# A change to a kernel

A Trainium2 kernel in raw Bass. Each change is traced through the code before it is run; then its result is given, and at the end why.

## The inputs

From the reference program:

~~~python
D_MODEL = 2048
BATCH = 1
SEQ = 256
DEPTH = 1
MIX_WIDTH = D_MODEL
RWKV_WIDTH = MIX_WIDTH // 2
RWKV_HEAD_DIM = 64
RWKV_HEADS = RWKV_WIDTH // RWKV_HEAD_DIM
DECAY_LORA = max(32, int(round(1.8 * RWKV_WIDTH ** 0.5 / 32)) * 32)
AAA_LORA = max(32, int(round(1.8 * RWKV_WIDTH ** 0.5 / 32)) * 32)
GATE_LORA = max(32, int(round(0.6 * RWKV_WIDTH ** 0.8 / 32)) * 32)
RWKV_COLS = 3 * RWKV_WIDTH + DECAY_LORA + AAA_LORA + GATE_LORA
DIFF_WIDTH = MIX_WIDTH - RWKV_WIDTH
DIFF_HEAD_DIM = 64
DIFF_V_DIM = 2 * DIFF_HEAD_DIM
DIFF_HEADS = DIFF_WIDTH // DIFF_V_DIM
DIFF_COLS = 3 * DIFF_WIDTH
IN_COLS = RWKV_COLS + DIFF_COLS
D_FF = 4 * D_MODEL
ROPE_THETA = 10000.0
Q_BLOCK = 128
LN_EPS = 1e-5
RWKV_GN_EPS = 64e-5
SUBLN_EPS = 1e-5
DEEPNORM_ALPHA = (2 * DEPTH) ** 0.25
DEEPNORM_BETA = (8 * DEPTH) ** -0.25
kernel_name = "hymba_rwkv7_diffattn_deepnorm"
~~~

The reference program's inputs, by name, type and shape:

~~~text
x: float32 [1, 256, 2048]
positions: int32 [1, 256]
w_in: float32 [1, 2048, 6432]
mu_shift: float32 [1, 3360]
rwkv_w0: float32 [1, 1024]
rwkv_w_up: float32 [1, 64, 1024]
rwkv_a0: float32 [1, 1024]
rwkv_a_up: float32 [1, 64, 1024]
rwkv_g_up: float32 [1, 160, 1024]
rwkv_k_k: float32 [1, 1024]
rwkv_k_a: float32 [1, 1024]
rwkv_r_k: float32 [1, 16, 64]
rwkv_gn_gain: float32 [1, 1024]
rwkv_gn_bias: float32 [1, 1024]
diff_lambda_q1: float32 [1, 64]
diff_lambda_k1: float32 [1, 64]
diff_lambda_q2: float32 [1, 64]
diff_lambda_k2: float32 [1, 64]
diff_subln_gain: float32 [1, 128]
w_out: float32 [1, 2048, 2048]
ln1_gain: float32 [1, 2048]
ln1_bias: float32 [1, 2048]
w_ff1: float32 [1, 2048, 8192]
w_ff2: float32 [1, 8192, 2048]
ln2_gain: float32 [1, 2048]
ln2_bias: float32 [1, 2048]
~~~

## The kernel

This version passes the check below. Parts that the changes do not touch are left out, as marked.

~~~python
import math
from contextlib import ExitStack
import numpy as np
import concourse.bass as bass
from concourse import mybir
ALU = mybir.AluOpType
ACT = mybir.ActivationFunctionType
F32 = mybir.dt.float32
F32R = mybir.dt.float32r
I32 = mybir.dt.int32
AX_X = mybir.AxisListType.X
P = 128
D = 2048
S = 256
TT_ = S // P
DFF = 4 * D
RW = D // 2
HD = 64
NB = RW // P
DH = 8
KT = D // P
C = 64
NC = S // C
LORA_W, LORA_A, LORA_G = 64, 64, 160
RCOLS = 3 * RW + LORA_W + LORA_A + LORA_G
# ... lines 26 to 31 left out
SLAB = 2048
G_LORA, N_LORA = 0, 3
G_MIX = G_LORA + N_LORA
N_QK = 8
N_MIX = 3 * RW // 256 + N_QK
PER = 5
G_VD = G_MIX + 2 * N_MIX
G_OUT = G_VD + 8
G_FF1 = G_OUT + KT
N_FF1 = DFF // 256
G_FF2 = G_FF1 + 2 * N_FF1
G_END = G_FF2 + DFF // P
NST, NHL = 4, 2
# ... lines 45 to 49 left out
C_SU, C_IU, C_ID, C_BD = 0, P, 2 * P, 3 * P
C_CSU, C_CIU, C_CID = 4 * P, 4 * P + C, 4 * P + 2 * C
C_SMALL = 4 * P + 3 * C
# ... lines 53 to 58 left out
def shape_constants():
    p, q = np.arange(P)[:, None], np.arange(P)[None, :]
    same = p // C == q // C
    out = np.zeros((P, C_ALL), np.float32)
    out[:, C_SU:C_SU + P] = same & (p < q)
    out[:, C_IU:C_IU + P] = same & (p <= q)
    out[:, C_ID:C_ID + P] = p == q
    out[:, C_BD:C_BD + P] = same
    r, e = p % C, np.arange(C)[None, :]
    out[:, C_CSU:C_CSU + C] = r < e
    out[:, C_CIU:C_CIU + C] = r <= e
    out[:, C_CID:C_CID + C] = r == e
    for n in range(6):
        m = 1 << n
        lower = (r // (2 * m) == e // (2 * m)) & (r // m % 2 == 1) & (e // m % 2 == 0)
        upper = (r // (2 * m) == e // (2 * m)) & (r // m % 2 == 0) & (e // m % 2 == 1)
        out[:, C_LEV + n * C:C_LEV + (n + 1) * C] = lower if n == 0 else lower | (r == e)
        if n == 0:
            out[:, C_LEV + 6 * C:C_LEV + 7 * C] = upper
    causal = np.where(q > p, NEG, 0.0)
    out[:, C_ATT:C_ATT + P] = causal
    out[:, C_ATT + 2 * P:C_ATT + 3 * P] = causal
    out[:C, C_SUMW + 14] = 1.0
    out[C:, C_SUMW + 15] = 1.0
    out[:, C_SUMW + 30 + 7] = 1.0
    for b in range(NB):
        at = C_SEL + b * P
        out[2 * b, at:at + C] = 1.0
        out[2 * b + 1, at + C:at + P] = 1.0
        out[b, at + NB * P:at + NB * P + P] = 1.0
    return out
def build(nc, t):
    ctx = ExitStack()
    with ctx:
        BASE, SL_BYTES = 16512, 8192
        SMALL = BASE + 25 * SL_BYTES
        def at(name, slot, shape, dtype=F32, byte=0):
            return nc.alloc_sbuf_tensor_at(name, shape, dtype, offset=BASE + slot * SL_BYTES + byte)
        def small(name, col, shape, dtype=F32):
            return nc.alloc_sbuf_tensor_at(name, shape, dtype, offset=SMALL + 4 * col)
        def sem(name):
            return ctx.enter_context(nc.semaphore(name))
        stage = [at(f"stage{i}", i, [P, SLAB]) for i in range(NST)]
        whi = [at(f"whi{i}", 4 + i, [P, SLAB], F32R) for i in range(NHL)]
        wlo = [at(f"wlo{i}", 6 + i, [P, SLAB], F32R) for i in range(NHL)]
        acthi = at("acthi", 8, [P, KT, S], F32R)
        actlo = at("actlo", 10, [P, KT, S], F32R)
# ... lines 106 to 124 left out
        yt = at("yt", 12, [P, KT, S])
# ... lines 126 to 148 left out
        gm = [at("gm0", 20, [P, NB, P]), at("gm1", 20, [P, NB, P], byte=4096), at("gm2", 11, [P, NB, P], byte=4096)]
# ... lines 150 to 152 left out
        ginv = at("ginv", 21, [2 * NB, S], byte=4096)
        sumg = at("sumg", 21, [P, 32], byte=5120)
        yf = at("yf", 20, [P, NB, S])
# ... lines 156 to 173 stand in the diff
        sums = small("sums", 1960, [P, 2, 4])
        coef = small("coef", 1968, [P, 2, 4])
        lam = small("lam", 1976, [P, 4])
        stats = [small("stats0", 1984, [P, 4, 6]), small("stats1", 1944, [P, 4, 6])]
        moments = [small("moments0", 2008, [P, 4]), small("moments1", 1968, [P, 4])]
        ps = ctx.enter_context(nc.psum_tensor("ps", [P, 8, 512], F32))
        s_stage = [sem(f"stage_loaded{i}") for i in range(NST)]
        s_hi, s_lo, s_used = sem("hi_ready"), sem("lo_ready"), sem("slab_used")
        s_free, s_mix = sem("acc_free"), sem("mix_scaled")
        s_x = [sem(f"x_loaded{i}") for i in range(4)]
        s_xhi, s_xlo = sem("act_hi_ready"), sem("act_lo_ready")
        s_cst, s_pos, s_attc, s_levc, s_gup = (
            sem("consts_loaded"), sem("positions_loaded"), sem("attention_consts_loaded"),
# ... lines 187 to 193 stand in the diff
        s_ang, s_sin, s_tab = sem("angle_step"), sem("sines_ready"), sem("rotary_tables_ready")
        s_rotc, s_rotm, s_rotd = sem("rot_copied"), sem("rot_multiplied"), sem("rotary_done")
        s_sq, s_ss, s_nrm = sem("kk_squares"), sem("kk_sums"), sem("kk_norms")
# ... lines 197 to 219 left out
            sem("norm_windows_loaded"), sem("sum_windows_loaded"), sem("head_rows_loaded"), sem("norm_rows_loaded"), sem("out_sums_read"),
            sem("heads_spread"), sem("gn_inverses"), sem("gn_spread"))
        s_mean, s_cen, s_gsq, s_var, s_sd, s_gn, s_gate, s_yg = (
# ... lines 223 to 233 stand in the diff
            return vec[:, v + n:v + n + 1]
        def vcol(v, blk):
            return vec[:, bass.ds(blk + v, 1)]
        def over(ap, n):
            return ap.unsqueeze(1).broadcast_to([ap.shape[0], n, ap.shape[1]])
        def f(ap):
            return ap.bitcast(F32)
        SU, IU, ID = cst[:, C_SU:C_SU + P], cst[:, C_IU:C_IU + P], cst[:, C_ID:C_ID + P]
# ... lines 242 to 254 left out
        READ = 6
# ... lines 256 to 259 left out
        def head_at(n, part):
            h, r = divmod(n - part, HEAD_STEPS)
            return h if r == 0 and 0 <= h < DH else None
        def updates(n):
            return sum(lev not in (0, READ) for lev, _ in STEPS[:n + 1])
# ... lines 265 to 274 stand in the diff
        def _(sp):
            def slab(n, k, src):
                if not (isinstance(n, int) and n < NST):
                    sp.wait_ge(s_lo, n - (NST - 1))
                sp.dma_start(stage[k % NST][:, :], src).then_inc(s_stage[k % NST], 16)
            def slabs(base, first, last, src):
                with sp.Fori(first, last) as i:
                    for k in range(4):
                        slab(i * 4 + (base + k), base + k, src[bass.ds(i * 4 + k, 1), :, :])
            def x_piece(j):
                sp.dma_start(xstage[:, 4 * j:4 * j + 4, :], t["xT"][:, 4 * j:4 * j + 4, :]).then_inc(s_x[j], 16)
            x_piece(0)
            slab(0, 0, t["w_in"][0])
            for j in range(1, 4):
# ... lines 289 to 294 stand in the diff
            sp.dma_start(cst[:, :], t["consts"][:, 0:C_SMALL]).then_inc(s_cst, 16)
            slab(3, 3, t["w_in"][3])
            sp.dma_start(posi[:, :], t["positions"].partition_broadcast(P)).then_inc(s_pos, 16)
            slabs(4, 0, (G_OUT - 4) // 4, t["w_in"][4:, :, :])
            for g in range(G_OUT // 4 * 4, G_OUT):
                slab(g, g, t["w_in"][g])
            sp.wait_ge(s_lo, G_OUT)
            sp.dma_start(amask[:, :], t["consts"][:, C_ATT:C_ATT + 3 * P]).then_inc(s_attc, 16)
            for j in range(4):
                sp.dma_start(lamv[:, j, :], t["lam"][j:j + 1, :].partition_broadcast(P)).then_inc(s_attc, 16)
# ... lines 305 to 308 left out
            sp.dma_start(sumw[:, :], t["consts"][:, C_SUMW:C_SUMW + 48]).then_inc(s_sumw, 16)
            sp.wait_ge(s_kb, 2)
            sp.dma_start(sel16[:, :, :], t["consts"][0:2 * NB, C_SEL:C_SEL + NB * P]
                         .rearrange("p (h q) -> p h q", q=P)).then_inc(s_sel16, 16)
            sp.dma_start(sumg[:, :], t["consts"][:, C_SUMW:C_SUMW + 32]).then_inc(s_sumg, 16)
            sp.wait_ge(s_sp, 2 * (NC - 1))
            sp.dma_start(gup[:, :, :], t["g_up"]).then_inc(s_gup, 16)
            sp.wait_ge(s_ydn, 4)
            for g in range(G_OUT, G_OUT + 4):
# ... lines 318 to 335 stand in the diff
            def mm(out, lhsT, rhs, start=True, stop=True):
                return pe.matmul(out, lhsT, rhs, start=start, stop=stop, skip_group_check=True)
            def halves_ready(g):
                pe.wait_ge(s_hi, g + 1)
                pe.wait_ge(s_lo, g + 1)
            def chunk(b0, g, k0, width=256, slabs=2, ready=None):
                kts = SLAB // width
                for s in range(slabs):
                    w = (k0 + s) % NHL
                    halves_ready(g + s)
                    for j in range(kts):
                        k = s * kts + j
                        if ready and k % 4 == 0:
                            pe.wait_ge(ready[0], ready[1] + k // 4)
                        for fb in range(width // P):
                            acc = ps[:, b0 + fb, 0:S]
                            cols = slice(j * width + fb * P, j * width + fb * P + P)
                            mm(acc, whi[w][:, cols], acthi[:, k, :], start=(k == 0), stop=False)
# ... lines 354 to 374 stand in the diff
            chunk(2, 2, 2, width=128, slabs=1)
            pe.wait_ge(s_cst, 16)
# ... lines 377 to 379 left out
            for a in range(TT_):
                for q in range(2):
                    mm(ps[:, 4 + 2 * a + q, :], wt[:, tok(a)], wup[:, 512 * q:512 * q + 512]).then_inc(s_z, 1)
            for n in range(2 * NB):
# ... lines 384 to 388 left out
                if n < NB:
                    mm(ps[:, bk, 0:S], aup[64:128, P * b:P * b + P], wa[64:128, :]).then_inc(s_item, 1)
# ... lines 391 to 395 left out
            with pe.Fori(0, NB // 4) as i:
                for jj in range(2):
                    for c in range(PER):
                        m, k0 = PER * jj + c, G_MIX + 2 * (PER * jj + c)
# ... lines 400 to 407 left out
            for m in range(2):
                pe.wait_ge(s_free, 2 + N_MIX - 1 + m)
                for s in range(4):
# ... lines 411 to 413 left out
                    for j in range(4):
                        k = 4 * s + j
                        for a in range(TT_):
                            acc = ps[:, 2 * m + a, :]
                            cols = slice(512 * j, 512 * j + 512)
# ... lines 419 to 528 left out
            for n in range(12):
                src = [lambda b: krv[:, 2 * NB + b, :], lambda b: bt[:, b, :], lambda b: ki[:, b, :]][n // 4]
# ... lines 531 to 654 left out
            gate(3)
            pe.wait_ge(s_sel16, 16)
# ... lines 657 to 704 stand in the diff
                return act.activation(out, in_, func, **kw)
            def hi(g, k0):
                act.wait_ge(s_stage[k0 % NST], (g - k0) * 4 + 16 * (k0 // NST + 1))
                if not (isinstance(g, int) and g < 2):
                    act.wait_ge(s_used, g - 1)
# ... lines 710 to 716 stand in the diff
            x_hi(0)
            hi(0, 0)
            for j in range(1, 4):
                x_hi(j)
            hi(1, 1)
            hi(2, 2)
            act.wait_ge(s_vec, 1)
            act.wait_ge(s_used, 2)
            A(wa[:, :], ps[:, 0, 0:S], ACT.Copy, scale=col(V_OMMU, 24))
            A(sg[0][:, :], ps[:, 1, 0:S], ACT.Copy, scale=col(V_OMMU, 25)).then_inc(s_mix, 1)
# ... lines 727 to 729 left out
            act.wait_ge(s_used, 3)
            A(sg[1][:, :], ps[:, 2, 0:S], ACT.Copy, scale=col(V_OMMU, 26)).then_inc(s_mix, 1)
# ... lines 732 to 737 left out
            for n in range(2 * NB):
                b, bk = n % NB, 4 + n % 4
                act.wait_ge(s_item, n + 1)
                if n < NB:
                    A(bt[:, b, :], ps[:, bk, 0:S], ACT.Sigmoid, bias=col(V_A0, b)).then_inc(s_itemd, 1)
# ... lines 743 to 751 left out
            with act.Fori(0, NB // 4) as i:
                for jj in range(2):
                    for c in range(PER):
                        m, k0 = PER * jj + c, G_MIX + 2 * (PER * jj + c)
                        p0 = 2 * (m % 2)
                        hi(i * (4 * PER) + (k0 + 2), k0 + 2)
                        if c == 1:
                            act.wait_ge(s_free, i * (2 * PER) + (PER * jj + 3))
                            for fb in range(2):
                                b = i * 4 + (2 * jj + fb)
                                last = A(sqt[:, fb, :], krv[:, bass.ds(b, 1), :].squeeze(1), ACT.Square,
                                         scale=vcol(V_KK, b))
# ... lines 764 to 769 left out
                        if c < 3:
                            for fb in range(2):
                                blk = i * 4 + (NB * c + 2 * jj + fb)
                                last = A(krv[:, bass.ds(blk, 1), :].squeeze(1), ps[:, p0 + fb, 0:S], ACT.Copy,
                                         scale=vcol(V_OMMU, blk))
# ... lines 775 to 794 left out
            def probs(h):
# ... lines 796 to 798 left out
                for c in range(2):
                    for a in range(TT_):
                        o = (0, P)[a]
                        last = A(pr[:, c, o:o + P * (a + 1)], sm[:, c, o:o + P * (a + 1)], ACT.Exp,
                                 scale=HD ** -0.5, bias=nmx[:, 0, 2 * c + a:2 * c + a + 1],
# ... lines 804 to 841 left out
            for g in range(4):
                if g % 2 == 0:
                    act.wait_ge(s_z1p, g // 2 + 1)
                A(z1[:, 2 * g:2 * g + 2, :, :].rearrange("p b a q -> p (b a q)"), ps[:, 4 * (g // 2) + 2 + g % 2, :],
                  ACT.Copy).then_inc(s_z1, 1)
            for c in range(NC):
                a, cb = c // 2, C * (c % 2)
                for G in range(2):
                    act.wait_ge(s_u, 2 * c + G + 1)
                    A(um[cb:cb + C, 4 * G:4 * G + 4, a, :],
                      ps[cb:cb + C, 3 * G + 1, :].rearrange("p (b q) -> p b q", b=4), ACT.Copy).then_inc(s_uc, 1)
            def copied(g):
                act.wait_ge(s_y, 2 * (g // 2) + 2)
                A(yf[:, 2 * g:2 * g + 2, :].rearrange("p b (a c q) -> p c (b a) q", a=TT_, c=2),
                  banks(4 + 2 * (g // 2), 2, 256 * (g % 2), 256 * (g % 2) + 256).rearrange("p c (u q) -> p c u q", q=C),
                  ACT.Copy).then_inc(s_yc, 1)
# ... lines 858 to 867 left out
            hi(G_OUT, G_OUT)
            squared(3)
            act.wait_ge(s_var, 1)
# ... lines 871 to 903 stand in the diff
                if not last:
                    hi(i * 4 + (k0 + 3), k0 + 3)
                act.wait_ge(s_used, i * 4 + (k0 + 2))
                A(hid[:, bass.ds(i * 4 + 2 * k, 2), :], ps[:, 2 * k:2 * k + 2, 0:S], ACT.Relu).then_inc(s_relu, 1)
            with act.Fori(0, N_FF1 // 2 - 1) as i:
# ... lines 909 to 929 stand in the diff
            def lo(g, k0):
                dve.wait_ge(s_hi, g + 1)
                if not (isinstance(g, int) and g < 2):
                    dve.wait_ge(s_used, g - 1)
                TTn(wlo[k0 % NHL][:, :], stage[k0 % NST][:, :], f(whi[k0 % NHL][:, :]), ALU.subtract
                    ).then_inc(s_lo, 1)
            def mix(out, acc, mu):
                return STT(out[:, 1:S], acc[:, 0:S - 1], mu, out[:, 1:S], ALU.mult, ALU.add)
            def x_lo(j):
                dve.wait_ge(s_xhi, j + 1)
                TTn(actlo[:, 4 * j:4 * j + 4, :], xstage[:, 4 * j:4 * j + 4, :], f(acthi[:, 4 * j:4 * j + 4, :]),
                    ALU.subtract).then_inc(s_xlo, 1)
# ... lines 942 to 947 left out
            dve.wait_ge(s_vecl, 16)
            TS(vec[:, V_OMMU:V_OMMU + 27], vec[:, V_MU:V_MU + 27], -1.0, 1.0, ALU.mult, ALU.add)
            TS(vec[:, V_OMKA:V_OMKA + 8], vec[:, V_KA:V_KA + 8], -1.0, 1.0, ALU.mult, ALU.add)
            TS(vec[:, V_G08:V_G08 + 1], vec[:, V_SG:V_SG + 1], 1.0 - LAMBDA_INIT, None, ALU.mult).then_inc(s_vec, 1)
# ... lines 952 to 986 left out
            with dve.Fori(0, NB // 4) as i:
                for jj in range(2):
                    def pair(x, o=0):
# ... lines 990 to 993 left out
                    for c in range(PER):
                        m, k0 = PER * jj + c, G_MIX + 2 * (PER * jj + c)
# ... lines 996 to 1138 left out
            for c in range(NC):
# ... lines 1140 to 1149 left out
                for G in range(2):
# ... lines 1151 to 1155 left out
                    else:
                        TTn(st[c + 1][:, bs, :], pp, st[c][:, bs, :], ALU.add).then_inc(s_stm, 1)
                        dve.wait_ge(s_stm, 2 * (c - 1) + G + 1)
                        TTn(st[c + 1][:, bs, :], st[c + 1][:, bs, :], gm[c][:, bs, :], ALU.mult).then_inc(s_st, 1)
            def centred(g):
                y512 = yf[:, 2 * g:2 * g + 2, :].rearrange("p b q -> p (b q)")
                dve.wait_ge(s_mean, g + 1)
                STT(y512, ps[:, g, :], -1.0 / HD, y512, ALU.mult, ALU.add).then_inc(s_cen, 1)
            def finished(g):
                bl = slice(2 * g, 2 * g + 2)
                dve.wait_ge(s_bc, g + 1)
                TTn(yf[:, bl, :], yf[:, bl, :], ps[:, g, :].rearrange("p (b q) -> p b q", b=2), ALU.mult).then_inc(s_gn, 1)
# ... lines 1168 to 1177 left out
                last.then_inc(s_yg, 1)
            for g in range(4):
                centred(g)
            dve.wait_ge(s_sd, 1)
            dve.reciprocal(ginv[:, :], ginv[:, :]).then_inc(s_ginv, 1)
            def split(src, n, h, used):
# ... lines 1184 to 1203 stand in the diff
                chain += 1
# ... lines 1205 to 1249 stand in the diff
                if not last:
                    lo(i * 4 + (k0 + 3), k0 + 3)
                dve.wait_ge(s_relu, i * 2 + (k + 1))
                h2 = hid[:, bass.ds(i * 4 + 2 * k, 2), :]
                TTn(h2, ps[:, 2 * k:2 * k + 2, 0:S], h2, ALU.mult).then_inc(s_ff, 1)
            with dve.Fori(0, N_FF1 // 2 - 1) as i:
# ... lines 1256 to 1274 stand in the diff
            with pool.Fori(0, NB // 2) as j:
                def pair(x):
                    return x[:, bass.ds(j * 2, 2), :]
                kk, bb, kb_, e = pair(krv), pair(bt), pair(ki), pair(e2)
                kt = kr[:, bass.ds(j * 2, 2), :, 0, :]
                pool.wait_ge(s_kk, j + 1)
                PT(bb, bb, kk, ALU.mult).then_inc(s_pl, 1)
                PT(kt, kt, kk.rearrange("p b (a q) -> p b a q", a=TT_), ALU.mult).then_inc(s_pl, 1)
                pool.wait_ge(s_pl, j * 4 + 2)
                PT(bb, bb, e, ALU.mult).then_inc(s_pl, 1)
                PT(kb_, kb_, e, ALU.mult).then_inc(s_pl, 1)
# ... lines 1286 to 1292 left out
            for c in range(3):
# ... lines 1294 to 1297 left out
                PT(gm[c][:, :, :], over(BD, NB), gam[:, :, c:c + 1].broadcast_to([P, NB, P]), ALU.mult
                   ).then_inc(s_gm, 1)
            pool.wait_ge(s_hi, G_OUT + 1)
# ... lines 1301 to 1320 stand in the diff
    w_in = a["w_in"][0]
    def cut(w, c0, width, slabs):
        piece = w[:, c0:c0 + width].reshape(slabs, KT // slabs, P, width)
        return piece.transpose(0, 2, 1, 3).reshape(slabs, P, -1)
    slabs = [cut(w_in, 3 * RW, 256, 2), cut(w_in, RCOLS - P, P, 1)]
    for j in range(RW // 256):
# ... lines 1327 to 1329 left out
    ff1 = np.concatenate([cut(a["w_ff1"][0], 256 * j, 256, 2) for j in range(N_FF1)])
    def blocks(v):
        return np.asarray(v).reshape(-1, P).T
    mu = a["mu_shift"][0]
    inv_freq = np.float32(10000.0) ** (-np.arange(0, HD, 2, dtype=np.float32) / np.float32(HD))
    vecs = np.concatenate([
        blocks(mu[RW:2 * RW]), blocks(mu[0:RW]), blocks(mu[2 * RW:3 * RW]),
        blocks(mu[3 * RW:3 * RW + 2 * P]), blocks(mu[RCOLS - P:RCOLS]),
        blocks(a["rwkv_k_k"][0]), blocks(a["rwkv_k_a"][0]), blocks(a["rwkv_r_k"][0].reshape(-1)),
        blocks(a["rwkv_a0"][0]), blocks(a["rwkv_gn_gain"][0]), blocks(a["rwkv_gn_bias"][0]),
        a["diff_subln_gain"][0].reshape(P, 1),
        np.tile(inv_freq, 4).reshape(P, 1).astype(np.float32),
# ... lines 1342 to 1347 stand in the diff
    gup[P - (LORA_G - P):, 1, :] = g_up[P:LORA_G]
    x = a["x"][0]
# ... lines 1350 to 1357 stand in the diff
    }
    return {k: np.ascontiguousarray(v) for k, v in out.items()}
# ... lines 1360 to 1370 left out
~~~

## The check

Each version is built for the chip and then run in the instruction-level simulator with its race detector on. The run must end, and the outputs must be finite and agree with the reference within bounds. A version can fail by a data race, a semaphore race, a deadlock, NaN or inf, wrong values, a read of memory that it has not written, or a refusal by the build. The simulator fills memory that was never written with NaN and refuses most reads of bytes that still belong to an earlier tile.

## Change 1, to the kernel above

~~~diff
--- before.py
+++ after.py
@@ -156,18 +156,20 @@
         gup = at("gup", 10, [P, 2, RW])
         gsq = at("gsq", 24, [P, NB, S])
         xres = at("xres", 22, [P, TT_, D])
-        gain1 = at("gain1", 14, [P, D])
-        bias1 = at("bias1", 15, [P, D])
+        x1f = at("x1f", 14, [P, KT, S])
+        gain1 = at("gain1", 12, [P, D])
+        bias1 = at("bias1", 13, [P, D])
         hid = at("hid", 14, [P, DFF // P, S])
-        gain2 = at("gain2", 12, [P, D])
-        bias2 = at("bias2", 13, [P, D])
+        gain2 = at("gain2", 8, [P, D])
+        bias2 = at("bias2", 9, [P, D])
         cst = small("cst", 0, [P, C_SMALL])
+        lncol = small("lncol", C_SMALL, [P, 2, KT])
         vec = small("vec", 768, [P, V_ALL])
         wt = small("wt", 888, [65, S])
         wa = small("wa", 888 + 256, [P, S])
         sg = [small(f"sg{i}", 888 + 512 + 256 * i, [P, S]) for i in range(2)]
-        shi = [small(f"shi{i}", 888 + 256 * i, [P, S], F32R) for i in range(2)]
-        slo = [small(f"slo{i}", 888 + 512 + 256 * i, [P, S], F32R) for i in range(2)]
+        shi = [at(f"shi{i}", 24, [P, 2, S], F32R, byte=2048 * i) for i in range(2)]
+        slo = [at(f"slo{i}", 24, [P, 2, S], F32R, byte=4096 + 2048 * i) for i in range(2)]
         gam = small("gam", 1912, [P, NB, NC])
         mx = small("mx", 1944, [P, 2, 4])
         nmx = small("nmx", 1952, [P, 2, 4])
@@ -187,7 +189,7 @@
             sem("level_masks_loaded"), sem("gate_up_loaded"))
         s_ln1c, s_ln2c, s_xres, s_out = (
             sem("ln1_vectors_loaded"), sem("ln2_vectors_loaded"), sem("x_reloaded"), sem("output_stored"))
-        s_vecl = sem("vectors_loaded")
+        s_vecl, s_lncol = sem("vectors_loaded"), sem("ln1_columns_loaded")
         s_vec, s_lup = sem("vectors_ready"), sem("lora_weights_loaded")
         s_lora, s_z, s_sig = sem("lora_activated"), sem("decay_logits"), sem("decay_sigmoid")
         s_item, s_itemd, s_gam = sem("rate_or_cumsum"), sem("rate_or_cumsum_done"), sem("chunk_decay_kept")
@@ -223,11 +225,11 @@
             sem("gn_means"), sem("gn_centred"), sem("gn_squares"), sem("gn_vars"), sem("gn_roots"),
             sem("gn_step"), sem("gate_ready"), sem("rwkv_out_ready"))
         s_ahi, s_alo = sem("moving_hi_ready"), sem("moving_lo_ready")
-        s_row, s_ln, s_std, s_rs, s_nrmq, s_gq, s_lnd, s_lnp, s_lnk = (
-            sem("row_sums_ready"), sem("ln_moments"), sem("ln_roots"), sem("ln_scales"), sem("ln_normalised"),
+        s_row, s_ln, s_std, s_rs, s_nrmq, s_nrmd, s_gq, s_lnd, s_lnp, s_lnk = (
+            sem("row_sums_ready"), sem("ln_moments"), sem("ln_roots"), sem("ln_scales"), sem("ln_normalised"), sem("ln_normalised_vector"),
             sem("ln_gained"), sem("ln_done_vector"), sem("ln_done_pool"), sem("ln_chain"))
         s_pg = sem("ln_gained_pool")
-        s_xt, s_x1h, s_x1l = sem("x1_transposed"), sem("x1_hi"), sem("x1_lo")
+        s_xt, s_x1h, s_x1f, s_x1l = sem("x1_transposed"), sem("x1_hi"), sem("x1_scaled"), sem("x1_lo")
         s_relu, s_ff = sem("relu_ready"), sem("hidden_ready")
         block = ctx.enter_context(nc.Block())
         def col(v, n=0):
@@ -265,10 +267,14 @@
         def level_before(n):
             lev, s = STEPS[n]
             return STEPS.index((lev - 1, s))
-        def ln_done(eng, n, a, q):
-            eng.wait_ge((s_lnp, s_lnd)[a], 4 * n + q + 1)
+        HALF = D // 2
+        BY_POOL, BY_VECTOR = ((0, 0), (0, 1), (1, 0)), ((0, 2), (0, 3), (1, 1), (1, 2), (1, 3))
+        def xt_bank(pair):
+            return (2, 3, 4, 5, 6, 7, 2, 3)[pair]
         def hr(hp):
             return slice(HD * hp, HD * hp + HD)
+        def quarter(q):
+            return slice(512 * q, 512 * q + 512)
         def tok(a):
             return slice(P * a, P * a + P)
         @block.sync
@@ -289,6 +295,7 @@
                 x_piece(j)
             slab(1, 1, t["w_in"][1])
             sp.dma_start(vec[:, 0:V_IN], t["vecs"]).then_inc(s_vecl, 16)
+            sp.dma_start(lncol[:, :, :], t["ln1_cols"]).then_inc(s_lncol, 16)
             slab(2, 2, t["w_in"][2])
             sp.dma_start(wup[:, :], t["w_up"]).then_inc(s_lup, 16)
             sp.dma_start(aup[64:128, :], t["a_up"]).then_inc(s_lup, 16)
@@ -318,18 +325,23 @@
                 slab(g, g, t["w_out"][g - G_OUT])
             sp.wait_ge(s_y, 4)
             sp.dma_start(xres[:, :, :], t["x"].rearrange("(a p) d -> p a d", p=P)).then_inc(s_xres, 16)
+            slabs(G_OUT + 4, 0, KT // 4 - 1, t["w_out"][4:, :, :])
+            slabs(G_FF1, 0, 1, t["w_ff1"])
+            sp.wait_ge(s_alo, KT)
             sp.dma_start(gain1[:, :], t["ln1_gain"].partition_broadcast(P)).then_inc(s_ln1c, 16)
             sp.dma_start(bias1[:, :], t["ln1_bias"].partition_broadcast(P)).then_inc(s_ln1c, 16)
-            slabs(G_OUT + 4, 0, KT // 4 - 1, t["w_out"][4:, :, :])
-            slabs(G_FF1, 0, N_FF1 // 2, t["w_ff1"])
+            slabs(G_FF1, 1, N_FF1 // 2, t["w_ff1"])
+            slabs(G_FF2, 0, 2, t["w_ff2"])
+            sp.wait_ge(s_used, G_FF2)
             sp.dma_start(gain2[:, :], t["ln2_gain"].partition_broadcast(P)).then_inc(s_ln2c, 16)
             sp.dma_start(bias2[:, :], t["ln2_bias"].partition_broadcast(P)).then_inc(s_ln2c, 16)
-            slabs(G_FF2, 0, DFF // P // 4, t["w_ff2"])
-            for a in range(TT_):
-                for q in range(4):
-                    ln_done(sp, 1, a, q)
-                    cols = slice(512 * q, 512 * q + 512)
-                    sp.dma_start(t["out"][tok(a), cols], xres[:, a, cols]).then_inc(s_out, 16)
+            slabs(G_FF2, 2, DFF // P // 4, t["w_ff2"])
+            for a, q in ((0, 0), (0, 2), (0, 1), (0, 3), (1, 1), (1, 0), (1, 2), (1, 3)):
+                if (a, q) in BY_POOL:
+                    sp.wait_ge(s_lnp, 8 + BY_POOL.index((a, q)) + 1)
+                else:
+                    sp.wait_ge(s_lnd, BY_VECTOR.index((a, q)) + 1)
+                sp.dma_start(t["out"][tok(a), quarter(q)], xres[:, a, quarter(q)]).then_inc(s_out, 16)
             sp.wait_ge(s_out, 16 * 4 * TT_)
         @block.tensor
         def _(pe):
@@ -354,21 +366,21 @@
                             mm(acc, whi[w][:, cols], actlo[:, k, :], start=False, stop=False)
                             last = mm(acc, wlo[w][:, cols], acthi[:, k, :], start=False, stop=(k == KT - 1))
                     last.then_inc(s_used, 1)
-            def rows(g, k0, n, first, last_, each=False):
-                w, h = k0 % NHL, n % 2
+            def rows(g, k0, n, h, first, last_, each=False):
+                w, b = k0 % NHL, n % 2
                 halves_ready(g)
-                outs = [(a, q) for a in range(TT_) for q in range(4)]
-                if isinstance(g, int) and g == G_OUT:
-                    outs = [(a, q) for q in range(4) for a in range(TT_)]
-                for a, q in outs:
-                    if isinstance(g, int) and g == G_OUT:
+                order = [(a, q, kk) for kk in range(2) for q in range(2) for a in range(TT_)]
+                if each:
+                    order = [(a, q, kk) for a in range(TT_) for q in range(2) for kk in range(2)]
+                for a, q, kk in order:
+                    if isinstance(g, int) and g == G_OUT and kk == 0 and a == 0:
                         pe.wait_ge(s_yg, q + 1)
-                    acc = ps[:, 4 * a + q, :]
-                    cols = slice(512 * q, 512 * q + 512)
-                    mm(acc, shi[h][:, tok(a)], whi[w][:, cols], start=first, stop=False)
-                    mm(acc, slo[h][:, tok(a)], whi[w][:, cols], start=False, stop=False)
-                    last = mm(acc, shi[h][:, tok(a)], wlo[w][:, cols], start=False, stop=last_)
-                    if each and (a, q) != (TT_ - 1, 3):
+                    acc = ps[:, 4 * a + 2 * h + q, :]
+                    cols = slice(HALF * kk + 512 * q, HALF * kk + 512 * q + 512)
+                    mm(acc, shi[b][:, kk, tok(a)], whi[w][:, cols], start=(first and kk == 0), stop=False)
+                    mm(acc, slo[b][:, kk, tok(a)], whi[w][:, cols], start=False, stop=False)
+                    last = mm(acc, shi[b][:, kk, tok(a)], wlo[w][:, cols], start=False, stop=(last_ and kk == 1))
+                    if each and kk == 1 and (a, q) != (TT_ - 1, 1):
                         last.then_inc(s_row, 1)
                 last.then_inc(s_used, 1)
             chunk(0, 0, 0, ready=(s_xlo, 1))
@@ -657,48 +669,64 @@
             pe.wait_ge(s_ginv, 1)
             for g in range(4):
                 spread(g)
-            for n in range(4):
+            for n in range(KT):
                 pe.wait_ge(s_ahi, n + 1)
                 pe.wait_ge(s_alo, n + 1)
-                rows(G_OUT + n, G_OUT + n, n, n == 0, False)
-            with pe.Fori(1, KT // 4 - 1) as i:
-                for k in range(4):
-                    pe.wait_ge(s_ahi, i * 4 + (k + 1))
-                    pe.wait_ge(s_alo, i * 4 + (k + 1))
-                    rows(i * 4 + (G_OUT + k), G_OUT + k, k, False, False)
-            for n in range(KT - 4, KT):
-                pe.wait_ge(s_ahi, n + 1)
-                pe.wait_ge(s_alo, n + 1)
-                rows(G_OUT + n, G_OUT + n, n, False, n == KT - 1, each=(n == KT - 1))
-            for n in range(8):
-                a, j = n // 4, n % 4
-                ln_done(pe, 0, a, j)
-                for q in range(4):
-                    k = 4 * j + q
-                    last = pe.transpose(ps[:, n, P * q:P * q + P], xres[:, a, P * k:P * k + P], ID)
-                last.then_inc(s_xt, 1)
-            pe.wait_ge(s_x1h, 4)
-            chunk(0, G_FF1, G_FF1, ready=(s_x1l, 5))
+                h, kp = divmod(n, KT // 2)
+                if kp == 0 and h:
+                    pe.wait_ge(s_yg, 4)
+                rows(G_OUT + n, G_OUT + n, n, h, kp == 0, kp == KT // 2 - 1, each=(kp == KT // 2 - 1))
+            def turn(a, pair):
+                pe.wait_ge((s_nrmq, s_nrmd)[a], pair // 2 + 1)
+                for kk in range(2):
+                    o, k = S * kk + P * a, 2 * pair + kk
+                    last = pe.transpose(ps[:, xt_bank(pair), o:o + P], xres[:, a, P * k:P * k + P], ID)
+                if a:
+                    last.then_inc(s_xt, 1)
+            for pair in range(4):
+                turn(0, pair)
+            for pair in range(4):
+                turn(1, pair)
+            for s in range(2):
+                w = (G_FF1 + s) % NHL
+                halves_ready(G_FF1 + s)
+                for j in range(8):
+                    k = 8 * s + j
+                    if k == 4 or k == 8:
+                        for a in range(TT_):
+                            turn(a, k // 2 + 2)
+                            turn(a, k // 2 + 3)
+                    pe.wait_ge(s_x1l, k + 1)
+                    for fb in range(2):
+                        acc = ps[:, fb, 0:S]
+                        cols = slice(256 * j + fb * P, 256 * j + fb * P + P)
+                        mm(acc, whi[w][:, cols], acthi[:, k, :], start=(k == 0), stop=False)
+                        mm(acc, whi[w][:, cols], actlo[:, k, :], start=False, stop=False)
+                        last = mm(acc, wlo[w][:, cols], acthi[:, k, :], start=False, stop=(k == KT - 1))
+                last.then_inc(s_used, 1)
             chunk(2, G_FF1 + 2, G_FF1 + 2)
             with pe.Fori(1, N_FF1 // 2) as i:
                 for k in range(2):
                     pe.wait_ge(s_ff, i * 2 + (k - 1))
                     chunk(2 * k, i * 4 + (G_FF1 + 2 * k), G_FF1 + 2 * k)
-            pe.wait_ge(s_ff, N_FF1)
-            NF = DFF // P
-            for n in range(4):
-                pe.wait_ge(s_ahi, KT + n + 1)
-                pe.wait_ge(s_alo, KT + n + 1)
-                rows(G_FF2 + n, G_FF2 + n, n, n == 0, False)
-            with pe.Fori(1, NF // 4 - 1) as i:
-                for k in range(4):
-                    pe.wait_ge(s_ahi, i * 4 + (KT + k + 1))
-                    pe.wait_ge(s_alo, i * 4 + (KT + k + 1))
-                    rows(i * 4 + (G_FF2 + k), G_FF2 + k, k, False, False)
-            for n in range(NF - 4, NF):
-                pe.wait_ge(s_ahi, KT + n + 1)
-                pe.wait_ge(s_alo, KT + n + 1)
-                rows(G_FF2 + n, G_FF2 + n, n, False, n == NF - 1, each=(n == NF - 1))
+            NG = DFF // P // 4
+            for h in range(2):
+                pe.wait_ge(s_ff, N_FF1 - 1 + h)
+                g0 = h * NG // 2
+                for n in range(4 * g0, 4 * g0 + 4):
+                    pe.wait_ge(s_ahi, KT + n + 1)
+                    pe.wait_ge(s_alo, KT + n + 1)
+                    rows(G_FF2 + n, G_FF2 + n, n, h, n == 4 * g0, False)
+                with pe.Fori(g0 + 1, g0 + NG // 2 - 1) as i:
+                    for k in range(4):
+                        pe.wait_ge(s_ahi, i * 4 + (KT + k + 1))
+                        pe.wait_ge(s_alo, i * 4 + (KT + k + 1))
+                        rows(i * 4 + (G_FF2 + k), G_FF2 + k, k, h, False, False)
+                g1 = g0 + NG // 2 - 1
+                for n in range(4 * g1, 4 * g1 + 4):
+                    pe.wait_ge(s_ahi, KT + n + 1)
+                    pe.wait_ge(s_alo, KT + n + 1)
+                    rows(G_FF2 + n, G_FF2 + n, n, h, False, n == 4 * g1 + 3, each=(n == 4 * g1 + 3))
         @block.scalar
         def _(act):
             def A(out, in_, func, **kw):
@@ -710,7 +738,7 @@
                 A(whi[k0 % NHL][:, :], stage[k0 % NST][:, :], ACT.Copy).then_inc(s_hi, 1)
             def split(src, g, n, h):
                 act.wait_ge(s_used, g - 1)
-                A(shi[h][:, :], src, ACT.Copy).then_inc(s_ahi, 1)
+                A(shi[h][:, :, :], src, ACT.Copy).then_inc(s_ahi, 1)
             def x_hi(j):
                 act.wait_ge(s_x[j], 16)
                 A(acthi[:, 4 * j:4 * j + 4, :], xstage[:, 4 * j:4 * j + 4, :], ACT.Copy).then_inc(s_xhi, 1)
@@ -871,33 +899,31 @@
             A(ginv[:, :], ps[0:2 * NB, 0, 0:S], ACT.Sqrt, scale=1.0 / HD, bias=vec[0:2 * NB, V_GNEPS:V_GNEPS + 1]
               ).then_inc(s_sd, 1)
             act.wait_ge(s_ydn, 4)
-            A(shi[0][:, :], yt[:, 0, :], ACT.Copy).then_inc(s_ahi, 1)
-            with act.Fori(0, KT // 4 - 1) as i:
-                for k in range(4):
-                    hi(i * 4 + (G_OUT + k + 1), G_OUT + k + 1)
-                    split(yt[:, bass.ds(i * 4 + (k + 1), 1), :].squeeze(1), i * 4 + (G_OUT + k + 1), None, (k + 1) % 2)
-            for k in range(KT - 4, KT - 1):
-                hi(G_OUT + k + 1, G_OUT + k + 1)
-                split(yt[:, k + 1, :], G_OUT + k + 1, None, (k + 1) % 2)
+            A(shi[0][:, :, :], yt[:, 0:2, :], ACT.Copy).then_inc(s_ahi, 1)
+            for n in range(1, KT):
+                kp = n % (KT // 2)
+                hi(G_OUT + n, G_OUT + n)
+                if n >= 4 and n < 8:
+                    act.wait_ge(s_yg, kp - 3)
+                split(yt[:, 2 * kp:2 * kp + 2, :], G_OUT + n, None, n % 2)
             def root(n, a):
                 act.wait_ge(s_ln, TT_ * n + a + 1)
                 A(moments[a][:, 2:3], moments[a][:, 1:2], ACT.Sqrt, bias=col(V_LNEPS)).then_inc(s_std, 1)
-            def normalise(n, a):
-                act.wait_ge(s_rs, TT_ * n + a + 1)
-                for q in range(4):
-                    x = xres[:, a, 512 * q:512 * q + 512]
-                    A(x, x, ACT.Identity, scale=moments[a][:, 2:3], bias=moments[a][:, 3:4]).then_inc(s_nrmq, 1)
+            def normalise(a, q):
+                x = xres[:, a, quarter(q)]
+                A(x, x, ACT.Identity, scale=moments[a][:, 2:3], bias=moments[a][:, 3:4]).then_inc(s_nrmq, 1)
             hi(G_FF1, G_FF1)
             root(0, 0)
+            act.wait_ge(s_rs, 1)
             normalise(0, 0)
+            normalise(0, 1)
             root(0, 1)
-            normalise(0, 1)
-            for n in range(8):
-                act.wait_ge(s_xt, n + 1)
-                a, j = n // 4, n % 4
-                A(acthi[:, 4 * j:4 * j + 4, tok(a)], ps[:, n, :].rearrange("p (k q) -> p k q", k=4), ACT.Copy
-                  ).then_inc(s_x1h, 1)
+            normalise(0, 2)
+            normalise(0, 3)
             hi(G_FF1 + 1, G_FF1 + 1)
+            for k in range(KT):
+                act.wait_ge(s_x1f, k + 1)
+                A(acthi[:, k, :], x1f[:, k, :], ACT.Copy).then_inc(s_x1h, 1)
             def ff1(i, k, last=False):
                 k0 = G_FF1 + 2 * k
                 hi(i * 4 + (k0 + 2), k0 + 2)
@@ -909,21 +935,28 @@
                 for k in range(2):
                     ff1(i, k)
             for k in range(2):
+                if k == 1:
+                    act.wait_ge(s_ff, 1)
+                    A(shi[0][:, :, :], hid[:, 0:2, :], ACT.Copy).then_inc(s_ahi, 1)
                 ff1(N_FF1 // 2 - 1, k, k == 1)
-            act.wait_ge(s_ff, 1)
-            A(shi[0][:, :], hid[:, 0, :], ACT.Copy).then_inc(s_ahi, 1)
-            NF = DFF // P
+            NG = DFF // P // 4
+            for n in range(1, 4):
+                hi(G_FF2 + n, G_FF2 + n)
+                act.wait_ge(s_ff, n + 1)
+                split(hid[:, 2 * n:2 * n + 2, :], G_FF2 + n, None, n % 2)
             act.wait_ge(s_ff, N_FF1)
-            with act.Fori(0, NF // 4 - 1) as i:
-                for k in range(4):
-                    hi(i * 4 + (G_FF2 + k + 1), G_FF2 + k + 1)
-                    split(hid[:, bass.ds(i * 4 + (k + 1), 1), :].squeeze(1), i * 4 + (G_FF2 + k + 1), None, (k + 1) % 2)
-            for k in range(NF - 4, NF - 1):
-                hi(G_FF2 + k + 1, G_FF2 + k + 1)
-                split(hid[:, k + 1, :], G_FF2 + k + 1, None, (k + 1) % 2)
-            for a in range(TT_):
-                root(1, a)
-                normalise(1, a)
+            for h in range(2):
+                with act.Fori((1, NG // 2)[h], (NG // 2, NG)[h]) as i:
+                    for k in range(4):
+                        hi(i * 4 + (G_FF2 + k), G_FF2 + k)
+                        split(hid[:, bass.ds(i * 8 + (2 * k - h * DFF // P), 2), :], i * 4 + (G_FF2 + k), None, k % 2)
+            root(1, 0)
+            act.wait_ge(s_rs, 3)
+            normalise(0, 0)
+            root(1, 1)
+            normalise(0, 1)
+            act.wait_ge(s_rs, 4)
+            normalise(1, 0)
         @block.vector
         def _(dve):
             TTn, TS, STT = dve.tensor_tensor, dve.tensor_scalar, dve.scalar_tensor_tensor
@@ -1184,20 +1217,12 @@
                 dve.wait_ge(s_ahi, n + 1)
                 if used is not None:
                     dve.wait_ge(s_used, used)
-                TTn(slo[h][:, :], src, f(shi[h][:, :]), ALU.subtract).then_inc(s_alo, 1)
+                TTn(slo[h][:, :, :], src, f(shi[h][:, :, :]), ALU.subtract).then_inc(s_alo, 1)
             dve.wait_ge(s_gate, 4)
-            split(yt[:, 0, :], 0, 0, None)
+            split(yt[:, 0:2, :], 0, 0, None)
             for g in range(4):
                 finished(g)
             dve.wait_ge(s_lo, G_OUT + 1)
-            with dve.Fori(0, KT // 4 - 1) as i:
-                for k in range(4):
-                    lo(i * 4 + (G_OUT + k + 1), G_OUT + k + 1)
-                    split(yt[:, bass.ds(i * 4 + (k + 1), 1), :].squeeze(1), i * 4 + (k + 1), (k + 1) % 2,
-                          i * 4 + (G_OUT + k))
-            for k in range(KT - 4, KT - 1):
-                lo(G_OUT + k + 1, G_OUT + k + 1)
-                split(yt[:, k + 1, :], k + 1, (k + 1) % 2, G_OUT + k)
             chain = 0
             def link(ins):
                 nonlocal chain
@@ -1205,45 +1230,60 @@
                 ins.then_inc(s_lnk, 1)
                 dve.wait_ge(s_lnk, chain)
             def add_and_measure(n, a, q):
-                if (a, q) == (TT_ - 1, 3):
-                    dve.wait_ge(s_used, (G_FF1, G_END)[n])
+                h, i = q // 2, 2 * a + q % 2
+                if i == 3:
+                    dve.wait_ge(s_used, ((G_OUT + KT // 2, G_FF1), (G_FF2 + DFF // P // 2, G_END))[n][h])
                 else:
-                    dve.wait_ge(s_row, 7 * n + 4 * a + q + 1)
-                x = xres[:, a, 512 * q:512 * q + 512]
+                    dve.wait_ge(s_row, 6 * n + 3 * h + i + 1)
+                x = xres[:, a, quarter(q)]
                 link(STT(x, x, ALPHA, ps[:, 4 * a + q, :], ALU.mult, ALU.add))
-                return dve.bn_stats(stats[a][:, q, :], x)
-            def scales(n, a, last):
+                last = dve.bn_stats(stats[a][:, q, :], x)
+                if q == 3:
+                    link(last)
+                    dve.bn_aggr(moments[a][:, 0:2], stats[a][:, :, :]).then_inc(s_ln, 1)
+            def scales(n, a):
                 m = moments[a]
-                link(last)
-                dve.bn_aggr(m[:, 0:2], stats[a][:, :, :]).then_inc(s_ln, 1)
                 dve.wait_ge(s_std, TT_ * n + a + 1)
                 link(dve.reciprocal(m[:, 2:3], m[:, 2:3]))
                 STT(m[:, 3:4], m[:, 0:1], -1.0, m[:, 2:3], ALU.mult, ALU.mult).then_inc(s_rs, 1)
-            def gained(n, q, gain, bias):
-                x, cols = xres[:, 1, 512 * q:512 * q + 512], slice(512 * q, 512 * q + 512)
-                dve.wait_ge(s_nrmq, 8 * n + 4 + q + 1)
-                TTn(x, x, gain[:, cols], ALU.mult).then_inc(s_gq, 1)
-                dve.wait_ge(s_gq, 4 * n + q + 1)
-                TTn(x, x, bias[:, cols], ALU.add).then_inc(s_lnd, 1)
-            def layer_norm(n, gain, bias):
-                for a in range(TT_):
-                    for q in range(4):
-                        last = add_and_measure(n, a, q)
-                    scales(n, a, last)
-                for q in range(4):
-                    gained(n, q, gain, bias)
-            def x1_low(n):
-                dve.wait_ge(s_x1h, n + 1)
-                a, j = n // 4, n % 4
-                TTn(actlo[:, 4 * j:4 * j + 4, tok(a)], ps[:, n, :].rearrange("p (k q) -> p k q", k=4),
-                    f(acthi[:, 4 * j:4 * j + 4, tok(a)]), ALU.subtract).then_inc(s_x1l, 1)
-            dve.wait_ge(s_xres, 16)
-            dve.wait_ge(s_ln1c, 32)
-            layer_norm(0, gain1, bias1)
-            for n in range(8):
-                x1_low(n)
+            def last_sweep(n):
+                add_and_measure(n, 0, 2)
+                add_and_measure(n, 0, 3)
+                add_and_measure(n, 1, 2)
+                scales(n, 0)
+                add_and_measure(n, 1, 3)
+            FIRST_SWEEP = ((0, 0), (0, 1), (1, 0), (1, 1))
+            for n in range(1, KT):
+                kp = n % (KT // 2)
+                lo(G_OUT + n, G_OUT + n)
+                split(yt[:, 2 * kp:2 * kp + 2, :], n, n % 2, G_OUT + n - 1)
+                if n == 9:
+                    dve.wait_ge(s_xres, 16)
+                if 9 <= n < 13:
+                    add_and_measure(0, *FIRST_SWEEP[n - 9])
+            last_sweep(0)
+            scales(0, 1)
+            dve.wait_ge(s_rs, 2)
+            def normalise(q):
+                x = xres[:, 1, quarter(q)]
+                TS(x, x, moments[1][:, 2:3], moments[1][:, 3:4], ALU.mult, ALU.add).then_inc(s_nrmd, 1)
+            def scaled(k):
+                dve.wait_ge(s_xt, k // 2 + 1)
+                TS(x1f[:, k, :], ps[:, xt_bank(k // 2), S * (k % 2):S * (k % 2) + S], lncol[:, 0, k:k + 1],
+                   lncol[:, 1, k:k + 1], ALU.mult, ALU.add).then_inc(s_x1f, 1)
+            dve.wait_ge(s_lncol, 16)
+            normalise(0)
+            normalise(1)
+            for k in range(4):
+                scaled(k)
+            normalise(2)
+            for k in range(4, 8):
+                scaled(k)
             dve.wait_ge(s_lo, G_FF1 + 1)
             lo(G_FF1 + 1, G_FF1 + 1)
+            normalise(3)
+            for k in range(8, KT):
+                scaled(k)
             def ff1(i, k, last=False):
                 k0 = G_FF1 + 2 * k
                 lo(i * 4 + (k0 + 2), k0 + 2)
@@ -1256,19 +1296,41 @@
                 for k in range(2):
                     ff1(i, k)
             for k in range(2):
+                if k == 1:
+                    split(hid[:, 0:2, :], KT, 0, None)
                 ff1(N_FF1 // 2 - 1, k, k == 1)
-            NF = DFF // P
-            split(hid[:, 0, :], KT, 0, None)
-            with dve.Fori(0, NF // 4 - 1) as i:
+            NG = DFF // P // 4
+            for n in range(1, 4):
+                lo(G_FF2 + n, G_FF2 + n)
+                split(hid[:, 2 * n:2 * n + 2, :], KT + n, n % 2, G_FF2 + n - 1)
+            with dve.Fori(1, NG // 2) as i:
                 for k in range(4):
-                    lo(i * 4 + (G_FF2 + k + 1), G_FF2 + k + 1)
-                    split(hid[:, bass.ds(i * 4 + (k + 1), 1), :].squeeze(1), i * 4 + (KT + k + 1), (k + 1) % 2,
-                          i * 4 + (G_FF2 + k))
-            for k in range(NF - 4, NF - 1):
-                lo(G_FF2 + k + 1, G_FF2 + k + 1)
-                split(hid[:, k + 1, :], KT + k + 1, (k + 1) % 2, G_FF2 + k)
+                    lo(i * 4 + (G_FF2 + k), G_FF2 + k)
+                    split(hid[:, bass.ds(i * 8 + 2 * k, 2), :], i * 4 + (KT + k), k % 2, i * 4 + (G_FF2 + k - 1))
+            for n in range(2 * NG, 2 * NG + 8):
+                lo(G_FF2 + n, G_FF2 + n)
+                split(hid[:, 2 * n - 4 * NG:2 * n - 4 * NG + 2, :], KT + n, n % 2, G_FF2 + n - 1)
+                if n == 2 * NG + 1:
+                    dve.wait_ge(s_lnp, 8)
+                if 1 <= n - 2 * NG < 5:
+                    add_and_measure(1, *FIRST_SWEEP[n - 2 * NG - 1])
+            with dve.Fori(NG // 2 + 2, NG) as i:
+                for k in range(4):
+                    lo(i * 4 + (G_FF2 + k), G_FF2 + k)
+                    split(hid[:, bass.ds(i * 8 + (2 * k - DFF // P), 2), :], i * 4 + (KT + k), k % 2,
+                          i * 4 + (G_FF2 + k - 1))
+            last_sweep(1)
             dve.wait_ge(s_ln2c, 32)
-            layer_norm(1, gain2, bias2)
+            dve.wait_ge(s_rs, 3)
+            for n, (a, q) in enumerate(BY_VECTOR):
+                if n == 1:
+                    scales(1, 1)
+                if n == 2:
+                    dve.wait_ge(s_rs, 4)
+                x, m = xres[:, a, quarter(q)], moments[a]
+                STT(x, x, m[:, 0:1], gain2[:, quarter(q)], ALU.subtract, ALU.mult).then_inc(s_gq, 1)
+                dve.wait_ge(s_gq, n + 1)
+                STT(x, x, m[:, 2:3], bias2[:, quarter(q)], ALU.mult, ALU.add).then_inc(s_lnd, 1)
         @block.gpsimd
         def _(pool):
             PT = pool.tensor_tensor
@@ -1301,20 +1363,27 @@
             PT(wlo[G_OUT % NHL][:, :], stage[G_OUT % NST][:, :], f(whi[G_OUT % NHL][:, :]), ALU.subtract
                ).then_inc(s_lo, 1)
             pool.wait_ge(s_hi, G_FF1 + 1)
-            pool.wait_ge(s_stage[(G_FF1 + 3) % NST], 16 * ((G_FF1 + 3) // NST + 1))
+            pool.wait_ge(s_lo, G_FF1)
             PT(wlo[G_FF1 % NHL][:, :], stage[G_FF1 % NST][:, :], f(whi[G_FF1 % NHL][:, :]), ALU.subtract
                ).then_inc(s_lo, 1)
-            def gained(n, gain, bias):
+            for k in range(KT):
+                pool.wait_ge(s_x1h, k + 1)
+                pool.wait_ge(s_x1f, k + 1)
+                PT(actlo[:, k, :], x1f[:, k, :], f(acthi[:, k, :]), ALU.subtract).then_inc(s_x1l, 1)
+            def gained(n, a, q, gain, bias):
+                x = xres[:, a, quarter(q)]
+                PT(x, x, gain[:, quarter(q)], ALU.mult).then_inc(s_pg, 1)
+                pool.wait_ge(s_pg, n)
+                PT(x, x, bias[:, quarter(q)], ALU.add).then_inc(s_lnp, 1)
+            pool.wait_ge(s_xt, KT // 2)
+            pool.wait_ge(s_ln1c, 32)
+            for a in range(TT_):
                 for q in range(4):
-                    x, cols = xres[:, 0, 512 * q:512 * q + 512], slice(512 * q, 512 * q + 512)
-                    pool.wait_ge(s_nrmq, 8 * n + q + 1)
-                    PT(x, x, gain[:, cols], ALU.mult).then_inc(s_pg, 1)
-                    pool.wait_ge(s_pg, 4 * n + q + 1)
-                    PT(x, x, bias[:, cols], ALU.add).then_inc(s_lnp, 1)
-            pool.wait_ge(s_ln1c, 32)
-            gained(0, gain1, bias1)
+                    gained(4 * a + q + 1, a, q, gain1, bias1)
             pool.wait_ge(s_ln2c, 32)
-            gained(1, gain2, bias2)
+            for n, (a, q) in enumerate(BY_POOL):
+                pool.wait_ge(s_nrmq, 4 + n + 1)
+                gained(8 + n + 1, a, q, gain2, bias2)
 OUT_SHAPE = (1, S, D)
 def layout(inputs):
     a = {k: np.asarray(v) for k, v in inputs.items()}
@@ -1342,6 +1411,9 @@
         np.tile(np.repeat(np.array([-1.0, 1.0], np.float32), 32), 2).reshape(P, 1),
         np.full((P, 1), GN_EPS, np.float32), np.full((P, 1), SUB_EPS, np.float32),
         np.full((P, 1), LN_EPS, np.float32)], axis=1)
+    def sweeps(w):
+        return w.reshape(-1, 2, P, 2, D // 2).transpose(3, 0, 2, 1, 4).reshape(-1, P, D)
+    ln1_cols = np.stack([blocks(a["ln1_gain"].reshape(-1)), blocks(a["ln1_bias"].reshape(-1))], axis=1)
     g_up = a["rwkv_g_up"][0]
     gup = np.zeros((P, 2, RW), np.float32)
     gup[:, 0, :] = g_up[0:P]
@@ -1350,8 +1422,8 @@
     out = {
         "x": x, "xT": x.T.reshape(KT, P, S).transpose(1, 0, 2),
         "positions": a["positions"].astype(np.int32).reshape(1, S),
-        "w_in": np.concatenate(slabs), "w_out": np.roll(a["w_out"][0].reshape(KT, P, D), DH, axis=0), "w_ff1": ff1,
-        "w_ff2": a["w_ff2"][0].reshape(DFF // P, P, D), "vecs": vecs, "consts": shape_constants(),
+        "w_in": np.concatenate(slabs), "w_out": sweeps(np.roll(a["w_out"][0], RW, axis=0)), "w_ff1": ff1,
+        "w_ff2": sweeps(a["w_ff2"][0]), "vecs": vecs, "ln1_cols": ln1_cols, "consts": shape_constants(),
         "w_up": np.concatenate([a["rwkv_w_up"][0], a["rwkv_w0"]]), "a_up": a["rwkv_a_up"][0], "g_up": gup,
         "lam": np.concatenate([a["diff_lambda_q1"], a["diff_lambda_k1"], a["diff_lambda_q2"], a["diff_lambda_k2"]]),
         "ln1_gain": a["ln1_gain"], "ln1_bias": a["ln1_bias"], "ln2_gain": a["ln2_gain"], "ln2_bias": a["ln2_bias"],
~~~

### Trace

1. Hunks in order, with G_OUT=51, G_FF1=67, G_FF2=131, G_END=195.
- Buffers: `x1f` in slots 14-15; `gain1`/`bias1` move to 12/13, `gain2`/`bias2` to 8/9; `lncol` is new; `shi`/`slo` become [P,2,S] in slot 24.
- Semaphores: `s_lncol`, `s_nrmd`, `s_x1f` are new.
- Helpers: `BY_POOL`, `BY_VECTOR`, `xt_bank`, `quarter`.
- SP: `lncol` load, moved gain loads, new store order.
- PE `rows`: banks `4a+2h+q`, two k-tiles per slab. Transposes are interleaved with the first FF1 chunk. FF2 runs in two sweeps.
- ACT: paired splits, partial normalise, `acthi` from `x1f`.
- DVE: sums inside the sweeps, `normalise`, `scaled`, fused final norm.
- Pool: `actlo`, a wait on `s_lo`, gains.
- Host: `sweeps`, `ln1_cols`.

2. Overlaps.
- `lncol` covers columns 704-735, below `vec` at 768.
- `shi` takes bytes 0-4095 and `slo` 4096-8191 of slot 24, which is `gsq`. Is `gsq` still read? ACT writes `shi[0]` after `act.wait_ge(s_var, 1)` and the Sqrt over all 16 variance rows. DVE writes `slo[0]` after `s_ahi` 1. The matmuls that read `gsq` and lines 1168-1177 are left out.
- `gain1` lies over `yt`. `sp.wait_ge(s_alo, KT)` follows the last DVE read, which itself waited `s_ahi` 16 and so the last ACT read.
- `gain2` lies over `acthi`. `s_used` 131 is the last FF1 matmul, and Pool's reads precede it through `s_x1l`.
- `hid[:, 0:2]` lies over `x1f`. The first Relu waits `s_used` 69, and that matmul waited `s_x1l` 16, so Pool and ACT have finished with `x1f`.

3. Values of `rows`. `sweeps` gives slab (h,kp) the columns kk·1024+c, from rows (2kp+kk)·128+p and output half h. `cols = HALF*kk + 512*q` matches, and bank 4a+2h+q holds quarter 2h+q, which `add_and_measure` reads as `ps[:, 4*a+q]`. Rolling by 1024 rows equals the former roll by 8 tiles. `start` is set only at `first and kk == 0`, once per bank.

4. Output projection banks. Sweep 0 writes banks 0,4 after `s_yg` 1 and banks 1,5 after `s_yg` 2, the old pairing of bank 4a+q with `s_yg` q+1. Sweep 1 (banks 2,3,6,7) waits `s_yg` 4. ACT at n=4 reads `yt[:, 8:10]` after `s_yg` 1, and at n=7 `yt[:, 14:16]` after `s_yg` 4. ACT rewrites `shi[n%2]` after `s_used` g-1, which is slab g-2, its last reader.

5. `s_row` gains 3 per sweep, for i=0,1,2. The waits `6n+3h+i+1` run 1-3, 4-6, 7-9, 10-12. For i=3 the waits are `s_used` 59, 67, 163, 195, the sweep ends. The DVE sums at n=9..12 read banks 0,1,4,5 while PE writes 2,3,6,7. The Trainium skill (PSUM — Partial Sum Buffer) counts a collision per bank and quadrant, so these do not collide.

6. First norm. DVE order is aggr(0) giving `s_ln` 1, add(1,2), `scales(0,0)` giving `s_rs` 1, add(1,3) giving `s_ln` 2, `scales(0,1)` giving `s_rs` 2. ACT's `root(0,1)` comes after two normalises that need only `s_rs` 1, so no cycle forms. `dve.wait_ge(s_rs, 2)` guards DVE's own read of `moments[1][:, 3:4]`.

7. Transposes against bank readers.
- Pairs 0-3 go to banks 2-5 after `s_nrmq` 1-2. That follows `s_rs` 1 and the linked adds on those banks.
- Pairs 4,5 go to banks 6,7 at k=4. Does add(1,3) still read bank 7? PE has already passed `s_nrmd` 2, which follows `s_rs` 2.
- Pairs 6,7 reuse banks 2,3 at k=8. PE waited `s_x1l` 8 at k=7, and Pool waited `s_x1f` 8, so `scaled(0..3)` is complete.
- `chunk(2, ...)` follows `s_x1l` 16, hence `scaled(15)`.
- `s_xt` rises in pair order on the a=1 turn. The Trainium skill (TensorE: Matmul & The Clock Gate) has matmuls completing in program order, so the a=0 half is also there.
- `scaled(k)` reads offset `S*(k%2)`, matching `o = S*kk + P*a`, with per-feature columns of `lncol` after `s_lncol` 16.

8. Deadlock in that stretch? `turn(1,4)` needs `s_nrmd` 3, issued after `scaled(0..3)`, which need only `s_xt` 2. PE k=4..7 needs `scaled(4..7)` and `s_xt` 4, both available. `halves_ready(68)` needs `lo(68)`. That waits on Pool's `s_lo` 68, on `s_hi` 69 from `hi(68)` ahead of ACT's copy loop, and on `s_used` 67. `turn(1,6)` needs `normalise(3)`, placed before `scaled(8)`. Every wait is met.

9. `s_lo` has two incrementers. Pool now waits `s_lo` 67, DVE's increment for slab 66, before adding the 68th. DVE waits 68 before adding the 69th. The removed `s_stage` wait implied the same value, since slab 70 is issued at `s_lo` 67. Pool's write of `wlo[1]` follows `s_hi` 68 and so `s_used` 66.

10. Pool's LN1 gain rewrites `xres` after `s_xt` 8 and `s_ln1c` 32. `s_pg` and `s_lnp` reach 8, and DVE waits `s_lnp` 8 at n=33 before its first add. Pool touches no PSUM, and each of its two-step gain updates has `s_pg` between the steps.

11. FF2.
- Sweep 0 starts at `s_ff` 31, when chunk 30 has left banks 0,1. Chunk 31 uses banks 2,3, which wait for `s_ff` 32.
- PE covers n=0-3, 4-27, 28-31, then 32-35, 36-59, 60-63.
- ACT issues `hi(131)` inside the last `ff1`, then n=1-3, i=1..7, i=8..15. The index `i*8+2k-64` runs 0..62 with width 2, inside `hid`.
- DVE covers 0, 1-3, 4-31, 32-39, 40-63.
- Both engines give 64 splits, and `s_ahi` and `s_alo` end at 80. The parity of `k0` equals that of g.
- The early `shi[0]` write comes after ACT's `s_used` 129, long past slab 65.
- How the builder bounds a register index with a negative constant is not printed.

12. Final norm. `s_nrmq` counts 4, then 5,6,7 for (0,0),(0,1),(1,0), equal to Pool's waits `4+n+1` in `BY_POOL` order. DVE computes ((x−mean)·gain)·rstd+bias, which is the same formula. `s_rs` 3 and 4 guard the moments, and `s_gq` n+1 separates the two steps. `scales(1,1)` needs `root(1,1)`, which needs only `s_ln` 4 and `s_rs` 3. SP waits `s_lnp` 9-11 and `s_lnd` 1-5 for eight distinct quarters, and `s_out` reaches 128.

13. No printed line yields a race, a cycle or a wrong index. The riskiest new access is the transposition of pairs 6,7 into banks 2,3, closed by `pe.wait_ge(s_x1l, k + 1)` at k=7. Next comes slot 24, closed by `act.wait_ge(s_var, 1)`. What remains open is unprinted: other users of slot 24, how the builder bounds a register index with a negative constant, and the declaration of `ln1_cols`. The version should pass.

Verdict before the run: it passes the check (chance of passing: 75 in 100).

### Result

The version passed the check.

## Why change 1 passed

A near version failed with a data race:

~~~text
PsumBankConflict: PSUM bank conflict (core 0): Activation READ(ps) and the earlier DVE READ(ps) both use PSUM bank 2, partitions 0-31, and nothing orders them: the earlier instruction is DVE instruction #447 and engine Activation is only synchronized with DVE instructions through #444.
[cut]
~~~

From that version to this one:

~~~diff
--- before.py
+++ after.py
@@ -922,9 +922,7 @@
             normalise(0, 3)
             hi(G_FF1 + 1, G_FF1 + 1)
-            act.wait_ge(s_lncol, 16)
             for k in range(KT):
-                act.wait_ge(s_xt, k // 2 + 1)
-                A(acthi[:, k, :], ps[:, xt_bank(k // 2), S * (k % 2):S * (k % 2) + S], ACT.Identity,
-                  scale=lncol[:, 0, k:k + 1], bias=lncol[:, 1, k:k + 1]).then_inc(s_x1h, 1)
+                act.wait_ge(s_x1f, k + 1)
+                A(acthi[:, k, :], x1f[:, k, :], ACT.Copy).then_inc(s_x1h, 1)
             def ff1(i, k, last=False):
                 k0 = G_FF1 + 2 * k
~~~

The most fragile place is the hand-off of the transposed tokens out of PSUM. Two engines need those values: DVE for `x1f` and ACT for `acthi`. In this version only DVE's `scaled(k)` reads `ps[:, xt_bank(k // 2), ...]`. ACT waits `act.wait_ge(s_x1f, k + 1)` and copies the SBUF tile with `A(acthi[:, k, :], x1f[:, k, :], ACT.Copy)`.

The near version had ACT read the same bank slice behind `act.wait_ge(s_xt, k // 2 + 1)`, the same value that releases `scaled(k)`. `s_xt` orders each reader after PE's transpose, not after the other reader. `xt_bank(0)` is 2, the bank in the message, which names an Activation read and an earlier DVE read. DVE instruction #447 is likely `scaled(0)` or `scaled(1)`; the message does not name it.

The deciding rule is in the Trainium skill (PSUM — Partial Sum Buffer): two engines on one bank and quadrant at once collide, a read against a read included, with status 1004 and mostly wrong data for the readers. The message agrees with the page.

The reuse of banks 2,3 for pairs 6,7 is held by `pe.wait_ge(s_x1l, k + 1)` at k=7, which reaches `scaled(0..3)` through Pool's `s_x1f` wait. The pass comes from the simulator; the chip was not run.

The trace in hindsight. Step 7 decided the forecast by ordering each transpose after the earlier readers of its bank and `scaled(k)` after `s_xt`. It tested PE writes against readers only. It did not ask whether ACT and DVE read one bank together, so `act.wait_ge(s_x1f, k + 1)` with the copy from `x1f` was never credited with avoiding that.

Step 2 (other users of slot 24), step 11 (the register index with the constant 64 subtracted) and step 13 (the declaration of `ln1_cols`) rested on what is not printed: left-out kernel lines, and for step 11 the builder. The pass settles all three for the build and the simulator.

To carry over. When a change gives a PSUM result two consumers on different engines, list every reader of each bank. A shared wait on the producer's semaphore does not order the readers, so check that one waits on the other or reads an SBUF copy.
